# A change to a kernel

A Trainium2 kernel in Tile. Each change is traced through the code before it is run; then its result is given, and at the end why.

## The inputs

From the reference program:

~~~python
D_MODEL = 1024
BATCH = 1
SEQ = 512
DEPTH = 2
DEC_BATCH = 1
DEC_SEQ = 32
PAST_LEN = 256
CHUNK = 64
N_META = 16
N_MIXERS = 2
N_GLA_LAYERS = (DEPTH + 1) // 2
N_MLA_LAYERS = DEPTH // 2
D_FF = 2816
RMS_EPS = 1e-6
GLA_HEADS = 4
GLA_KEY_DIM = D_MODEL // 2
GLA_VALUE_DIM = D_MODEL
GLA_DK = GLA_KEY_DIM // GLA_HEADS
GLA_DV = GLA_VALUE_DIM // GLA_HEADS
GLA_GATE_RANK = 16
GLA_GATE_NORMALIZER = 16.0
GLA_BLOCK = CHUNK
GLA_IN_DIM = 2 * GLA_KEY_DIM + 2 * GLA_VALUE_DIM + GLA_GATE_RANK
MLA_HEADS = 8
MLA_Q_RANK = 384
MLA_KV_RANK = 256
MLA_NOPE = 128
MLA_ROPE = 64
MLA_V = 128
MLA_DOWN_DIM = MLA_Q_RANK + MLA_KV_RANK + MLA_ROPE
ROPE_THETA = 10000.0
Q_BLOCK = 128
kernel_name = "hybrid_gla_mla_macaron_stream_step"
~~~

The reference program's inputs, by name, type and shape:

~~~text
x_prompt: float32 [1, 512, 1024]
x_sample: float32 [1, 32, 1024]
state_gla: float32 [1, 1, 4, 128, 256]
cache_mla_latent: float32 [1, 1, 256, 256]
cache_mla_rope: float32 [1, 1, 256, 64]
meta_tokens: float32 [16, 1024]
ffn1_norm: float32 [2, 1024]
ffn1_w_gate: float32 [2, 1024, 2816]
ffn1_w_up: float32 [2, 1024, 2816]
ffn1_w_down: float32 [2, 2816, 1024]
mix_norm: float32 [2, 1024]
gla_w_in: float32 [1, 1024, 3088]
gla_w_gate_up: float32 [1, 16, 512]
gla_b_gate: float32 [1, 512]
gla_head_norm: float32 [1, 256]
gla_w_out: float32 [1, 1024, 1024]
mla_w_down: float32 [1, 1024, 704]
mla_q_norm: float32 [1, 384]
mla_w_uq: float32 [1, 384, 1536]
mla_kv_norm: float32 [1, 256]
mla_w_uk: float32 [1, 256, 8, 128]
mla_w_uv: float32 [1, 256, 8, 128]
mla_w_out: float32 [1, 1024, 1024]
ffn2_norm: float32 [2, 1024]
ffn2_w_gate: float32 [2, 1024, 2816]
ffn2_w_up: float32 [2, 1024, 2816]
ffn2_w_down: float32 [2, 2816, 1024]
final_norm: float32 [1024]
~~~

## The kernel

This version passes the check below. Parts that the changes do not touch are left out, as marked.

~~~python
from contextlib import ExitStack
from functools import partial
import numpy as np
import concourse.bass as bass
import concourse.tile as tile
from concourse import mybir
from concourse._compat import with_exitstack
F32 = mybir.dt.float32
F32R = mybir.dt.float32r
I32 = mybir.dt.int32
AF = mybir.ActivationFunctionType
ALU = mybir.AluOpType
AX = mybir.AxisListType
PSUM = bass.MemoryType.PSUM
P = 128
D = 1024
ND = D // P
SEQ, LS, META, PAST, CHUNK = 512, 32, 16, 256, 64
T = SEQ + LS + META
TQ = SEQ + LS
KP = META + SEQ
KPAD = KP + 48
KS = PAST + LS
D_FF = 2816
FT = D_FF // P
GROUPS = ((0, 8), (8, 15), (15, 22))
GH, MH = 4, 8
GATE = 16
EPS = 1e-6
HALF_T = ((0, T // 2), (T // 2, T))
HALF_Q = ((0, TQ // 2), (TQ // 2, TQ))
SCALE = (128 + 64) ** -0.5
NEG = -3.0e38
RSQ_MAGIC = float(0x5F3759DF - 2**22 - 2**30)
NORM_COLS = {}
# ... lines 36 to 40 left out
NCOLS = _c
V_COLS = (256 + GATE, 256, 256, 256)
V_PARTS = ((3, 3, 2), (4, 4), (4, 4), (4, 4))
def weight_plan():
    plan = []
    def ffn(i, l):
        for gi, (f0, f1) in enumerate(GROUPS):
            for f in range(f0, f1):
                plan.append((("g", i, l, f), 8))
                plan.append((("u", i, l, f), 8))
            for m in range(ND):
                plan.append((("d", i, l, gi, m), f1 - f0))
    ffn(1, 0)
    for h in range(GH):
        plan.extend((("v", h, j), nk * V_COLS[h] / P) for j, nk in enumerate(V_PARTS[h]))
        plan.append((("q", h), 8))
        plan.append((("k", h), 8))
# ... lines 58 to 78 left out
PLAN, WSIZE = weight_plan()
class Normed(list):
    def __init__(self, net, name, halves):
        self.net, self.w0, self.halves, self.y = net, NORM_COLS[name], halves, None
        self.squared, self.scaled = [0, 0], [False, False]
    def parts(self, m, hf):
        net, nc = self.net, self.net.nc
        c = slice(*self.halves[hf])
        if not self:
            self.extend((net.xtile(), net.xtile()) for _ in range(ND))
            self.y = net.np_.tile([P, T], F32, name="yn", tag="yn")
        hm, w = net.h[:, m, c], net.nv[:, self.w0 + m:self.w0 + m + 1]
        hi, lo = self[m]
        nc.scalar.activation(hi[:, c], hm, AF.Copy, scale=w)
        nc.vector.scalar_tensor_tensor(lo[:, c], hm, w, hi[:, c].bitcast(F32), op0=ALU.mult, op1=ALU.subtract)
    def square(self, hf):
        c0, c1 = self.halves[hf]
        m = self.squared[hf]
        self.net.square(self.net.h[:, m, c0:c1], c1 - c0, hf, m == 0)
        self.squared[hf] += 1
    def __call__(self, m, hf):
        self.parts(m, hf)
        self.square(hf)
    def scale(self, hf):
        c = slice(*self.halves[hf])
        if not self.scaled[hf]:
            while self.squared[hf] < ND:
                self.square(hf)
            self.net.rsqrt_mean(hf, self.y[:, c], c.stop - c.start, D)
            self.scaled[hf] = True
        return self.y[:, c]
class Net:
    def __init__(self, ctx, tc, a):
        self.tc, self.nc, self.a, self.ctx = tc, tc.nc, a, ctx
        E = lambda **k: ctx.enter_context(tc.tile_pool(**k))
# ... lines 114 to 117 left out
        self.ps = E(name="ps", bufs=4, space=PSUM)
        nc = self.nc
        self.h = self.g.tile([P, ND, T], F32, name="h")
        self.nv = self.g.tile([P, NCOLS], F32, name="nv")
        self.ident = self.g.tile([P, P], F32, name="ident")
        self.ones = self.g.tile([P, P], F32, name="ones")
# ... lines 124 to 126 left out
    def bank(self, tag="ps"):
        return self.ps.tile([P, 512], F32, name=tag, tag=tag, bufs=5 if tag == 's' else 3)
    def xtile(self):
        return self.xp.tile([P, T], F32R, name="x", tag="x")
    def split(self, hi, lo, src):
        self.nc.scalar.copy(hi, src)
        self.nc.vector.tensor_tensor(lo, src, hi.bitcast(F32), op=ALU.subtract)
    def load(self, key, pieces=1):
# ... lines 135 to 137 left out
        raw = self.w.tile([P, 8 * P], F32, name="raw", tag="raw", bufs=2)
        hi = self.w.tile([P, 8, P], F32R, name="whi", tag="whi")
        lo = self.w.tile([P, 8, P], F32R, name="wlo", tag="wlo")
# ... lines 141 to 145 left out
        return hi, lo
    def prefetch(self, *keys):
        for key in keys:
            self.early[key] = self.load(key)
    def mm(self, out, w, b0, xs, cols):
        hi, lo = w
        c = slice(*cols)
        n = len(xs)
        pe = self.nc.tensor
        for k, (xh, xl) in enumerate(xs):
            pe.matmul(out, hi[:, b0 + k, :], xh[:, c], start=k == 0, stop=False)
            pe.matmul(out, lo[:, b0 + k, :], xh[:, c], start=False, stop=False)
        for k, (xh, xl) in enumerate(xs):
            pe.matmul(out, hi[:, b0 + k, :], xl[:, c], start=False, stop=k == n - 1)
    def mm3(self, out, a, b, first, last):
        pe = self.nc.tensor
        pe.matmul(out, a[0], b[0], start=first, stop=False)
        pe.matmul(out, a[1], b[0], start=False, stop=False)
        pe.matmul(out, a[0], b[1], start=False, stop=last)
    def square(self, src, n, half, first):
        nc = self.nc
        if first:
            acc = self.np_.tile([P, 280], F32, name="acc", tag="acc")
            self.accs[half] = acc
            nc.scalar.activation(acc[:, :n], src, AF.Square)
        else:
            acc = self.accs[half]
            sq = self.np_.tile([P, 280], F32, name="sq", tag="sq")
            nc.scalar.activation(sq[:, :n], src, AF.Square)
            nc.vector.tensor_tensor(acc[:, :n], acc[:, :n], sq[:, :n], op=ALU.add)
    def rsqrt_mean(self, half, y, n, dim):
        nc = self.nc
        s = self.bank("s")
        nc.tensor.matmul(s[:, :n], self.ones, self.accs[half][:, :n], start=True, stop=True)
        vh = self.np_.tile([P, 280], F32, name="vh", tag="vh", bufs=1)
        t = self.np_.tile([P, 280], F32, name="t", tag="t", bufs=1)
        self.rsqrt(y, s[:, :n], vh[:, :n], t[:, :n], dim)
    def rsqrt(self, y, s, vh, t, dim):
        v, act = self.nc.vector, self.nc.scalar
        v.tensor_scalar(vh, s, -0.5 / dim, -0.5 * EPS, op0=ALU.mult, op1=ALU.add)
        v.tensor_scalar(y.bitcast(I32), vh.bitcast(I32), -0.5, RSQ_MAGIC, op0=ALU.mult, op1=ALU.add)
        for _ in range(3):
            if y.shape[-1] > 1:
                act.activation(t, y, AF.Square)
            else:
                v.tensor_tensor(t, y, y, op=ALU.mult)
            v.tensor_tensor(t, t, vh, op=ALU.mult)
            v.scalar_tensor_tensor(y, t, 1.5, y, op0=ALU.add, op1=ALU.mult)
    def ffn(self, i, l, xs, halves, after):
        nc = self.nc
        with self.tc.tile_pool(name=f"act{i}{l}", bufs=1) as ap, \
                self.tc.tile_pool(name=f"tmp{i}{l}", bufs=3) as tp:
            for gi, (f0, f1) in enumerate(GROUPS):
                acts = [(ap.tile([P, T], F32R, name=f"ah{j}", tag=f"ah{j}"),
                         ap.tile([P, T], F32R, name=f"al{j}", tag=f"al{j}")) for j in range(f1 - f0)]
# ... lines 201 to 203 left out
                L = {}
                for f, hf in order:
# ... lines 206 to 211 left out
                    G = self.bank()
                    U = self.bank("s")
                    self.mm(G[:, :n], wg, 0, xs, halves[hf])
                    sg = tp.tile([P, 280], F32, name="sg", tag="sg")
# ... lines 216 to 220 left out
                    av = tp.tile([P, 280], F32, name="av", tag="av")
# ... lines 222 to 227 left out
                L = {}
                for m, hf in order:
# ... lines 230 to 234 left out
                    Y = self.bank()
# ... lines 236 to 240 left out
    def gla_constants(self, one):
        nc, a = self.nc, self.a
        mask = one.tile([P, T], F32, name="rmask")
        causal = one.tile([P, P], mybir.dt.uint32, name="causal")
        causs = one.tile([48, 48], mybir.dt.uint32, name="causs")
        wgu = one.tile([GATE, 512], F32, name="wgu")
        for t, name in ((wgu, "wgu"), (mask, "rmask"), (causal, "causal"), (causs, "causs")):
            nc.sync.dma_start(t, a[name])
        aTs = [one.tile([P, P], F32, name=f"aT{j}") for j in range(3)]
        aTq = [one.tile([48, 48], F32, name=f"aTq{j}") for j in range(2)]
        for t in aTs + aTq:
            nc.gpsimd.memset(t, 0.0)
        facs = [one.tile([P, 16], F32, name=f"fac{j}") for j in range(2)]
        for t in facs:
            nc.gpsimd.memset(t, 1.0)
        onec = one.tile([P, 1], F32, name="onec")
        nc.gpsimd.memset(onec, 1.0)
        return mask, causal, causs, wgu, aTs, aTq, facs, onec
    def gla(self, xs, after, one, con):
# ... lines 260 to 263 left out
        with ExitStack() as es:
            E = lambda **k: es.enter_context(tc.tile_pool(**k))
# ... lines 266 to 268 left out
            gd = one.tile([GATE, T], F32, name="gd")
            yt = one.tile([P, 5], F32, name="yt")
            npair = 0
            outs = [None] * GH
            def wout(g):
                order = [(m, hf) for m in range(ND) for hf in (0, 1)]
                if g == 1:
                    order = order[:8] + [(m, 0) for m in range(4, 8)] + [(m, 1) for m in range(4, 8)]
                L = {}
                for m, hf in order:
                    if m // 2 not in L:
                        L[m // 2] = self.load(("go", g, m // 2))
                    c0, c1 = HALF_T[hf]
                    Y = self.bank()
                    self.mm(Y[:, :c1 - c0], L[m // 2], 4 * (m % 2), outs[2 * g] + outs[2 * g + 1], (c0, c1))
                    nc.vector.tensor_tensor(self.h[:, m, c0:c1], Y[:, :c1 - c0], self.h[:, m, c0:c1], op=ALU.add)
                    if g == 1:
                        after(m, hf)
            def values(h):
                nv_ = V_COLS[h]
                wv = [self.load(("v", h, j)) for j in range(len(V_PARTS[h]))]
                if h == 0:
                    xs.scale(0)
                    xs.scale(1)
                ks = []
                for w, nk in zip(wv, V_PARTS[h]):
                    wh, wl = (t.rearrange("p a b -> p (a b)") for t in w)
                    ks.extend((wh[:, k * nv_:(k + 1) * nv_], wl[:, k * nv_:(k + 1) * nv_]) for k in range(nk))
                v = two.tile([P, 5, 256], F32, name="v")
                for i in (0, 1, 2, 3, 4) if h == 0 else (4, 0, 1, 2, 3):
                    c0 = i * P
                    c1 = min(c0 + P, T)
                    m = c1 - c0
                    V = self.bank()
                    out = V[:m, :nv_]
                    for (xh, xl), (wh, wl) in zip(xs, ks):
                        nc.tensor.matmul(out, xh[:, c0:c1], wh, start=wh is ks[0][0], stop=False)
                        nc.tensor.matmul(out, xl[:, c0:c1], wh, start=False, stop=False)
                    for (xh, xl), (wh, wl) in zip(xs, ks):
                        nc.tensor.matmul(out, xh[:, c0:c1], wl, start=False, stop=wl is ks[-1][1])
                    y = yt[:m, i:i + 1]
                    if h == 0:
                        tr = self.bank("s")
                        nc.tensor.transpose(tr[:m, :P], xs.y[:, c0:c1], self.ident)
                        nc.scalar.copy(y, tr[:m, 0:1])
                        gt = two.tile([P, GATE], F32, name="gt")
                        nc.scalar.activation(gt[:m], V[:m, 256:nv_], AF.Copy, scale=y)
                    nc.scalar.activation(v[:m, i, :], V[:m, :256], AF.Copy, scale=y)
                    if h == 0:
                        tr = self.bank("s")
                        nc.tensor.transpose(tr[:GATE, :m], gt[:m], self.ident[:m, :m])
                        nc.scalar.copy(gd[:, c0:c1], tr[:GATE, :m])
                return v
            def queries_keys(h):
                qg = two.tile([P, T], F32, name="qg")
                kg = two.tile([P, T], F32, name="kg")
                wq = self.load(("q", h))
                wk = self.load(("k", h))
                for w, dst, s in ((wq, qg, 128 ** -0.5), (wk, kg, 1.0)):
                    for c0, c1 in HALF_T:
                        Q = self.bank()
                        self.mm(Q[:, :c1 - c0], w, 0, xs, (c0, c1))
                        nc.vector.scalar_tensor_tensor(dst[:, c0:c1], Q[:, :c1 - c0], s, xs.y[:, c0:c1],
                                                       op0=ALU.mult, op1=ALU.mult)
                return qg, kg
            def gates(h):
                ab = one.tile([P, T], F32, name="ab")
                mn = one.tile([P, T], F32, name="mn")
                b = nv[:, bg + h:bg + h + 1]
                for c0, c1 in HALF_T:
                    Z = self.bank()
# ... lines 340 to 348 left out
                E1 = two.tile([P, T], F32, name="E1")
                E2 = mn
                E3 = one.tile([P, T], F32, name="E3")
# ... lines 352 to 364 left out
                elab = two.tile([P, 4, 1], F32, name="elab")
# ... lines 366 to 368 left out
            for h in range(GH):
                state = two.tile([P, 256], F32, name="state")
                nc.scalar.dma_start(state, a["state"][h])
                if h == 0:
                    v = values(h)
                    E1, E2, E3, fac, elab = gates(h)
                    qg, kg = queries_keys(h)
                else:
                    E1, E2, E3, fac, elab = gates(h)
                    qg, kg = queries_keys(h)
                    v = values(h)
                kd = two.tile([P, T], F32, name="kd")
                for c0, c1 in HALF_T:
# ... lines 382 to 385 left out
                qS = one.tile([P, T], F32, name="qS")
                nc.gpsimd.tensor_copy(qS[:, SEQ:TQ], qg[:, SEQ:TQ])
                nc.gpsimd.memset(qS[:, TQ:], 0.0)
                kS = one.tile([P, SEQ], F32, name="kS")
# ... lines 390 to 394 left out
                kts = one.tile([48, P], F32, name="kts")
# ... lines 396 to 398 left out
                kt = two.tile([P, 4, P], F32, name="kt")
# ... lines 400 to 404 left out
                ss = two.tile([P, 16], F32, name="ss")
                def head_norm(i, O, m):
                    junk = one.tile([P, 256], F32, name="junk")
                    nc.scalar.activation(junk[:m], O[:m, :256], AF.Square, accum_out=ss[:m, i:i + 1])
                    y = two.tile([P, 1], F32, name="yo", bufs=4)
                    t1 = two.tile([P, 1], F32, name="t1")
                    t2 = two.tile([P, 1], F32, name="t2")
                    self.rsqrt(y[:m], ss[:m, i:i + 1], t1[:m], t2[:m], 256)
                    o = two.tile([P, 256], F32, name="on", bufs=5)
                    nc.scalar.activation(o[:m], O[:m, :256], AF.Copy, scale=y[:m])
                    on.append(o)
                at = aTq[h % 2]
                A = self.bank("s")
                nc.tensor.matmul(A[:48, :48], kg[:, SEQ:T], qg[:, SEQ:T], start=True, stop=True)
                nc.vector.copy_predicated(at, causs, A[:48, :48])
                O = self.bank("s")
# ... lines 421 to 423 left out
                U = self.bank("s")
                nc.tensor.matmul(U[:, :256], kts[LS:48, :], v[LS:48, 4, :], start=True, stop=True)
                S = two.tile([P, 256], F32, name="S", bufs=3)
                nc.scalar.copy(S, U[:, :256])
                U = self.bank("s")
                nc.tensor.matmul(U[:, :256], kts[:LS, :], v[:LS, 4, :], start=True, stop=True)
                Sn = one.tile([P, 256], F32, name="Sn")
                nc.vector.scalar_tensor_tensor(Sn, state, E1[:, TQ - 1:TQ], U[:, :256], op0=ALU.mult, op1=ALU.add)
                nc.scalar.dma_start(a["o_ss"][h], Sn)
                for p in range(4):
                    c0 = p * P
                    A = self.bank("s")
# ... lines 436 to 442 left out
                    O = self.bank("s")
# ... lines 444 to 446 left out
                    U = self.bank("s")
                    nc.tensor.matmul(U[:, :256], kt[:, p, :], v[:, p, :], start=True, stop=True)
                    S2 = two.tile([P, 256], F32, name="S", bufs=3)
                    nc.vector.scalar_tensor_tensor(S2, S, elab[:, p, :], U[:, :256], op0=ALU.mult, op1=ALU.add)
                    S = S2
                nc.scalar.dma_start(a["o_sp"][h], S)
                r = []
                for m in (2 * h, 2 * h + 1):
                    wr = self.load(("r", m))
                    rt = two.tile([P, T], F32, name="r")
                    for c0, c1 in HALF_T:
                        R = self.bank()
# ... lines 459 to 464 left out
                ot = [(op.tile([P, T], F32R, name="o", tag="o"), op.tile([P, T], F32R, name="o", tag="o")) for _ in range(2)]
                for i0, i1, c0, c1 in ((1, 3, 0, 256), (0, 1, SEQ, T), (3, 5, 256, SEQ)):
                    n = c1 - c0
                    for j in range(2):
                        tr = self.bank("s")
                        for i in range(i0, i1):
                            m = 48 if i == 0 else P
                            nc.tensor.transpose(tr[:, (i - i0) * P:(i - i0) * P + m], on[i][:m, j * P:(j + 1) * P],
                                                self.ident[:m, :m])
                        of = two.tile([P, 256], F32, name="of")
# ... lines 475 to 479 left out
    def temp(self, tag):
        return self.np_.tile([P, 280], F32, name=tag, tag=tag, bufs=1 if tag in ("vh", "t", "y") else 2)
    def rope(self, sw, u, dst, src, n, cols):
        nc = self.nc
        c = slice(*cols)
        for i in range(4):
            j = i ^ 1
            nc.scalar.copy(sw[32 * i:32 * i + 32, :n], src[32 * j:32 * j + 32, :n])
        nc.vector.tensor_tensor(u[:, :n], src[:, :n], self.cos[:, c], op=ALU.mult)
        nc.gpsimd.tensor_tensor(sw[:, :n], sw[:, :n], self.sin[:, c], op=ALU.mult)
        nc.vector.tensor_tensor(dst, u[:, :n], sw[:, :n], op=ALU.add)
    def softmax(self, pool, p, parts):
        nc = self.nc
        st = pool.tile([P, 8], F32, name="st", tag="st", bufs=4)
# ... lines 494 to 506 left out
    def mla_constants(self, one):
        nc, a = self.nc, self.a
        r1 = lambda sh, name: one.tile(sh, F32R, name=name)
# ... lines 510 to 515 left out
        self.cos = one.tile([P, T], F32, name="cos")
        self.sin = one.tile([P, T], F32, name="sin")
        nc.scalar.dma_start(self.cos, a["cos"])
        nc.scalar.dma_start(self.sin, a["sin"])
        with self.tc.tile_pool(name="mlc", bufs=1) as tp:
            latT = tp.tile([P, 2, PAST], F32, name="latT")
            lat = tp.tile([P, 2, 256], F32, name="lat")
            rpT = tp.tile([P, PAST], F32, name="rpT")
            zero = tp.tile([P, 2, 48], F32, name="zero")
# ... lines 525 to 534 left out
    def mla(self, xs, after, one, kp, rp, ks, rs, kt, cq):
# ... lines 536 to 538 left out
        with ExitStack() as es:
            E = lambda **k: es.enter_context(tc.tile_pool(**k))
            two = E(name="ml2", bufs=2)
            with tc.tile_pool(name="mlk", bufs=1) as kp:
                ck = kp.tile([P, 2, T], F32, name="ck")
                cn = kp.tile([P, 2, T], F32, name="cn")
                krf = kp.tile([P, T], F32, name="krf")
                cq = kp.tile([P, 3, TQ], F32, name="cq")
# ... lines 547 to 550 left out
                L = [self.load(("wd", 0)), self.load(("wd", 1))]
                xs.scale(0)
                xs.scale(1)
                for hf, (c0, c1) in enumerate(HALF_T):
                    n = c1 - c0
                    for m in range(2):
                        Y = self.bank()
# ... lines 558 to 560 left out
                    y = self.np_.tile([P, 280], F32, name="y", tag="y", bufs=1)
# ... lines 562 to 570 left out
                for hf, (c0, c1) in enumerate(HALF_T):
                    n = c1 - c0
                    Y = self.bank()
# ... lines 574 to 576 left out
                    sw, u = (kp.tile([P, 280], F32, name=x, tag=x, bufs=2) for x in ("sw", "ru"))
# ... lines 578 to 582 left out
                yq = self.np_.tile([P, T], F32, name="yn", tag="yn")
                L = [self.load(("wd", 3 + m)) for m in range(2)]
                for hf, (c0, c1) in enumerate(HALF_Q):
                    n = c1 - c0
                    for m in range(3):
                        if m == 2 and len(L) == 2:
                            L.append(self.load(("wd", 5)))
                        Y = self.bank()
# ... lines 591 to 607 left out
    def attention(self, es, two, cqs, yq, kph, kpl, rph, rpl, ksh, ksl, rsh, rsl, kth, ktl, after):
        nc, tc, a = self.nc, self.tc, self.a
        pe = nc.tensor
        E = lambda **k: es.enter_context(tc.tile_pool(**k))
        at = E(name="at", bufs=1)
        pw = (256, 384, 512, 576)
        pt = [at.tile([P, w], F32, name=f"p{t}") for t, w in enumerate(pw)]
        for t in range(4):
            nc.gpsimd.memset(pt[t][:, META + (t + 1) * P:], 0.0)
        q = {}
        def queries(pr):
            ha, hb = 2 * pr, 2 * pr + 1
            W = {}
            def rotary(c0, c1):
                if "r" not in W:
                    W["r"] = self.load(("qr", pr))
                    W["n"] = self.load(("qn", pr))
                    for h in (ha, hb):
                        q[h] = (self.xtile(), self.xtile(), self.xtile())
                n = c1 - c0
                c = slice(c0, c1)
                Y = self.bank()
                self.mm(Y[:, :n], W["r"], 0, cqs, (c0, c1))
                qf = self.temp("y")
                self.rope(self.temp("sq"), self.temp("acc"), qf[:, :n], Y, n, (c0, c1))
                ra, rb = q[ha][2], q[hb][2]
                nc.scalar.copy(ra[:64, c], qf[:64, :n])
                nc.vector.tensor_tensor(ra[64:, c], qf[:64, :n], ra[:64, c].bitcast(F32), op=ALU.subtract)
                nc.scalar.copy(rb[64:, c], qf[64:, :n])
                nc.vector.tensor_tensor(rb[:64, c], qf[64:, :n], rb[64:, c].bitcast(F32), op=ALU.subtract)
            def plain(j, h, c0, c1):
                n = c1 - c0
                c = slice(c0, c1)
                Y = self.bank()
                self.mm(Y[:, :n], W["n"], 3 * j, cqs, (c0, c1))
                qf = self.temp(("vh", "t")[j])
                nc.vector.tensor_tensor(qf[:, :n], Y[:, :n], yq[:, c], op=ALU.mult)
                self.split(q[h][0][:, c], q[h][1][:, c], qf[:, :n])
            return [f for c in HALF_Q for f in (partial(rotary, *c), partial(plain, 0, ha, *c), partial(plain, 1, hb, *c))]
        oS = {}
        def sample(g):
            flat = lambda t: t.rearrange("p a b -> p (a b)")
            V = {}
            def latent():
                w = self.load(("ukT", g))
                ql = self.bank("s")
                for j in range(4):
                    qh, qlo, _ = q[4 * g + j]
                    for r in range(2):
                        out = ql[:, r * P + j * LS:r * P + (j + 1) * LS]
                        b = 2 * j + r
                        self.mm3(out, (w[0][:, b, :], w[1][:, b, :]), (qh[:, SEQ:TQ], qlo[:, SEQ:TQ]), True, True)
                V["q"] = at.tile([P, 2, P], F32R, name="qlh"), at.tile([P, 2, P], F32R, name="qll")
                self.split(flat(V["q"][0]), flat(V["q"][1]), ql[:, :256])
                V["r"] = at.tile([P, P], F32R, name="qrs")
                for j in range(4):
                    src = q[4 * g + j][2]
                    d = slice(j * LS, (j + 1) * LS)
                    if j % 2 == 0:
                        nc.gpsimd.tensor_copy(V["r"][:, d], src[:, SEQ:TQ].bitcast(F32))
                    else:
                        nc.gpsimd.tensor_copy(V["r"][:64, d], src[64:, SEQ:TQ].bitcast(F32))
                        nc.gpsimd.tensor_copy(V["r"][64:, d], src[:64, SEQ:TQ].bitcast(F32))
            def weights():
                qlh, qll = V["q"]
                s = self.bank("s")
                for r in range(2):
                    self.mm3(s[:, :KS], (qlh[:, r, :], qll[:, r, :]), (ksh[:, r, :], ksl[:, r, :]), r == 0, False)
                pe.matmul(s[:, :KS], V["r"], rsh, start=False, stop=False)
                pe.matmul(s[:, :KS], V["r"][:64, :], rsl[:64, :], start=False, stop=True)
                V["p"] = at.tile([P, KS], F32, name="psm")
                self.softmax(at, V["p"], [(s, KS, 0)])
            def turn():
                p = V["p"]
                tr = self.bank("s")
                for j in range(3):
                    n = min(P, KS - j * P)
                    pe.transpose(tr[:n, j * P:(j + 1) * P], p[:, j * P:j * P + n], self.ident)
                pth, ptl = V["t"] = at.tile([P, 3, P], F32R, name="pth"), at.tile([P, 3, P], F32R, name="ptl")
                self.split(flat(pth[:, :2, :]), flat(ptl[:, :2, :]), tr[:, :256])
                self.split(pth[:LS, 2, :], ptl[:LS, 2, :], tr[:LS, 256:384])
            def mix():
                pth, ptl = V["t"]
                ol = self.bank("s")
                for r in range(2):
                    for j in range(3):
                        n = min(P, KS - j * P)
                        rc = slice(r * P, (r + 1) * P)
                        self.mm3(ol[:, rc], (kth[:n, j, rc], ktl[:n, j, rc]), (pth[:n, j, :], ptl[:n, j, :]), j == 0, j == 2)
                V["o"] = at.tile([P, 2, P], F32R, name="qlh"), at.tile([P, 2, P], F32R, name="qll")
                self.split(flat(V["o"][0]), flat(V["o"][1]), ol[:, :256])
            def out():
                w = self.load(("uv", g))
                olh, oll = V["o"]
                o = self.bank("s")
                for j in range(4):
                    d = slice(j * LS, (j + 1) * LS)
                    for r in range(2):
                        b = 4 * r + j
                        self.mm3(o[:, d], (w[0][:, b, :], w[1][:, b, :]), (olh[:, r, d], oll[:, r, d]), r == 0, r == 1)
                oS[g] = at.tile([P, P], F32, name="oS")
                nc.scalar.copy(oS[g], o[:, :P])
            return [latent, weights, turn, mix, out]
        kt, vt = {}, {}
        def keys(h):
            def half(c0, c1):
                if c0 == 0:
                    kt[h] = two.tile([P, KP], F32R, name="kh", tag="kh"), two.tile([P, KP], F32R, name="kl", tag="kl")
                    W.append(self.load(("uk", h)))
                kh, kl = kt[h]
                Y = self.bank()
                self.mm(Y[:, :c1 - c0], W[0], 0, [(kph[:, r, :], kpl[:, r, :]) for r in range(2)], (c0, c1))
                self.split(kh[:, c0:c1], kl[:, c0:c1], Y[:, :c1 - c0])
            W = []
            return [partial(half, 0, KP // 2), partial(half, KP // 2, KP)]
        def values(pr):
            def piece(i):
                if i == 0:
                    vt[pr] = at.tile([P, 5, 256], F32R, name="vh"), at.tile([P, 5, 256], F32R, name="vl")
                    W.append(self.load(("uvp", pr)))
                vh, vl = vt[pr]
                n = P if i < 4 else 64
                c = slice(i * P, i * P + n)
                Y = self.bank()
                for r in range(2):
                    w = tuple(t[:, 2 * r:2 * r + 2, :].rearrange("p a b -> p (a b)") for t in W[0])
                    self.mm3(Y[:n, :256], (kph[:, r, c], kpl[:, r, c]), w, r == 0, r == 1)
                self.split(vh[:n, i, :], vl[:n, i, :], Y[:n, :256])
            W = []
            return [partial(piece, i) for i in range(5)]
        def scores(h, t):
            (qh, ql, qr), k = q[h], kt[h]
            hi = slice(0, 64) if h % 2 == 0 else slice(64, P)
            n = META + (t + 1) * P
            cols = [(0, n)] if n <= 512 else [(0, 272), (272, n)]
            qc = slice(t * P, (t + 1) * P)
            parts = []
            for c0, c1 in cols:
                s = self.bank("s")
                o = s[:, :c1 - c0]
                kc = slice(c0, c1)
                self.mm3(o, (qh[:, qc], ql[:, qc]), (k[0][:, kc], k[1][:, kc]), True, False)
                pe.matmul(o, qr[:, qc], rph[:, kc], start=False, stop=False)
                pe.matmul(o, qr[hi, qc], rpl[hi, kc], start=False, stop=True)
                parts.append((s, c1 - c0, c0))
            s, m, _ = parts[-1]
            nc.vector.memset(s[:64, m - 64:m], NEG)
            self.softmax(at, pt[t], parts)
        pT = {}
        def transposes(h, t):
            if t == 0:
                pT[h] = (at.tile([P, 4, 512], F32R, name="pTh"), at.tile([P, 4, 512], F32R, name="pTl"),
                         at.tile([64, P], F32R, name="eh"), at.tile([64, P], F32R, name="el"))
            pTh, pTl, eh, el = pT[h]
            nj = min(t + 2, 4)
            tr = self.bank("s")
            for j in range(nj):
                pe.transpose(tr[:, j * P:(j + 1) * P], pt[t][:, j * P:(j + 1) * P], self.ident)
            src = tr[:, :nj * P].rearrange("p (j c) -> p j c", c=P)
            self.split(pTh[:, :nj, t * P:(t + 1) * P], pTl[:, :nj, t * P:(t + 1) * P], src)
            if t == 3:
                tr = self.bank("s")
                pe.transpose(tr[:64, :P], pt[t][:, 512:576], self.ident)
                self.split(eh, el, tr[:64, :P])
        outs = {}
        def weigh(h):
            pTh, pTl, eh, el = pT[h]
            vh, vl = vt[h // 2]
            hc = slice((h % 2) * P, (h % 2) * P + P)
            O = self.bank()
            pe.matmul(O, vh[:, 0, hc], pTh[:, 0, :], start=True, stop=False)
            pe.matmul(O, vl[:, 0, hc], pTh[:, 0, :], start=False, stop=False)
            for j in range(1, 4):
                c = slice(P * (j - 1), 512)
                self.mm3(O[:, c], (vh[:, j, hc], vl[:, j, hc]), (pTh[:, j, c], pTl[:, j, c]), False, False)
            self.mm3(O[:, 384:512], (vh[:64, 4, hc], vl[:64, 4, hc]), (eh, el), False, False)
            pe.matmul(O, vh[:, 0, hc], pTl[:, 0, :], start=False, stop=True)
            oh, ol = self.xtile(), self.xtile()
            self.split(oh[:, :SEQ], ol[:, :SEQ], O)
            outs[h] = oh, ol
        def wout(heads):
            nk = len(heads)
            per = 8 // nk
            W = {}
            def piece(m, hf):
                if not W:
                    for h in heads:
                        j = h % 4
                        self.split(outs[h][0][:, SEQ:TQ], outs[h][1][:, SEQ:TQ], oS[h // 4][:, j * LS:(j + 1) * LS])
                if m // per not in W:
                    W[m // per] = self.load(("mo", heads[0], m // per))
                c0, c1 = HALF_Q[hf]
                Y = self.bank()
                self.mm(Y[:, :c1 - c0], W[m // per], nk * (m % per), [outs[h] for h in heads], (c0, c1))
                nc.vector.tensor_tensor(self.h[:, m, c0:c1], Y[:, :c1 - c0], self.h[:, m, c0:c1], op=ALU.add)
                if heads[-1] == MH - 1:
                    after(m, hf)
            if heads[-1] == MH - 1:
                return [partial(piece, m, hf) for hf in (0, 1) for m in range(ND)]
            return [partial(piece, m, hf) for m in range(ND) for hf in (0, 1)]
        def weave(main, fill):
            n = len(main)
            for i, f in enumerate(main):
                f()
                for g in fill[len(fill) * i // n:len(fill) * (i + 1) // n]:
                    g()
        for f in keys(0) + queries(0):
            f()
        weave([partial(scores, 0, t) for t in range(4)], keys(1) + values(0))
        wo = wout((0, 1)), wout((2, 3))
        fill = [queries(1) + keys(2), sample(0) + keys(3), values(1) + queries(2) + keys(4), keys(5) + wo[0][:8],
                values(2) + queries(3) + keys(6) + wo[0][8:], sample(1) + keys(7), values(3) + wo[1][:8], wo[1][8:]]
        for h in range(MH):
            main = []
            for t in range(4):
                main.append(partial(transposes, h, t))
                if h < MH - 1:
                    main.append(partial(scores, h + 1, t))
            weave(main, fill[h])
            weigh(h)
        for f in wout((4, 5, 6, 7)):
            f()
@with_exitstack
def tile_stream_step(ctx: ExitStack, tc: tile.TileContext, a: dict):
    nc = tc.nc
    net = Net(ctx, tc, a)
    nc.sync.dma_start(net.nv, a["nv"])
    xs = Normed(net, "f1_0", HALF_T)
    nc.scalar.copy(net.ident[:, :8], net.ones[:, :8])
    def x_in(k0, k1, hf):
        c0, c1 = HALF_T[hf]
        nc.sync.dma_start(net.h[:, k0:k1, c0:c1], a["xT"][:, k0:k1, c0:c1])
    def early(key, pieces):
        net.early[key] = net.load(key, pieces)
    x_in(0, 2, 0)
    xs.parts(0, 0)
    xs.parts(1, 0)
    early(("g", 1, 0, 0), 4)
    x_in(2, 8, 0)
    for m in range(2, ND):
        xs.parts(m, 0)
    early(("u", 1, 0, 0), 4)
    early(("g", 1, 0, 1), 2)
    early(("u", 1, 0, 1), 2)
    x_in(0, 4, 1)
    x_in(4, 8, 1)
    for m in range(ND):
        xs.parts(m, 1)
    nc.sync.dma_start(net.ident, a["ident"])
    ys = Normed(net, "mix_0", HALF_T)
    xs2 = Normed(net, "f2_0", HALF_T)
    with tc.tile_pool(name="gl1", bufs=1) as one:
        con = net.gla_constants(one)
        net.ffn(1, 0, xs, HALF_T, ys)
        net.gla(ys, xs2, one, con)
    xs = Normed(net, "f1_1", HALF_T)
    net.ffn(2, 0, xs2, HALF_T, xs)
    ys = Normed(net, "mix_1", HALF_T)
    xs2 = Normed(net, "f2_1", HALF_Q)
    with tc.tile_pool(name="ml1", bufs=1) as one:
        con = net.mla_constants(one)
        net.ffn(1, 1, xs, HALF_T, ys)
        net.mla(ys, xs2, one, *con)
    w0 = NORM_COLS["final"]
    def final(m, hf):
        c0, c1 = HALF_Q[hf]
        n = c1 - c0
        net.square(net.h[:, m, c0:c1], n, hf, m == 0)
        if m == ND - 1:
            y = net.np_.tile([P, 280], F32, name="y", tag="y", bufs=1)
            net.rsqrt_mean(hf, y[:, :n], n, D)
            for k in range(ND):
                nc.vector.scalar_tensor_tensor(net.h[:, k, c0:c1], net.h[:, k, c0:c1], net.nv[:, w0 + k:w0 + k + 1],
                                               y[:, :n], op0=ALU.mult, op1=ALU.mult)
                nc.sync.dma_start(a["o_y"][:, k, c0:c1], net.h[:, k, c0:c1])
    net.ffn(2, 1, xs2, HALF_Q, final)
def _blocks(w, nk):
    return w.reshape(nk, P, -1).transpose(1, 0, 2)
def _pack(i):
    out = np.empty(WSIZE, np.float32)
    w_in, go = i["gla_w_in"][0], i["gla_w_out"][0]
    wd, uq = i["mla_w_down"][0], i["mla_w_uq"][0].reshape(384, MH, 192)
    uk, uv, mo = i["mla_w_uk"][0], i["mla_w_uv"][0], i["mla_w_out"][0]
    for key, (off, n) in PLAN.items():
        t = key[0]
        if t in ("g", "u"):
            w = i[f"ffn{key[1]}_w_{'gate' if t == 'g' else 'up'}"][key[2]]
            b = _blocks(w[:, key[3] * P:(key[3] + 1) * P], 8)
        elif t == "d":
            f0, f1 = GROUPS[key[3]]
            m = key[4]
            b = _blocks(i[f"ffn{key[1]}_w_down"][key[2]][f0 * P:f1 * P, m * P:(m + 1) * P], f1 - f0)
        elif t in ("q", "k", "r"):
            c = {"q": 0, "k": 512, "r": 2048}[t] + key[1] * P
            b = _blocks(w_in[:, c:c + P], 8)
        elif t == "v":
            h, j = key[1:]
            w = w_in[:, 1024 + 256 * h:1280 + 256 * h]
            if h == 0:
                w = np.concatenate([w, w_in[:, 3072:]], 1)
            k0, nk = sum(V_PARTS[h][:j]), V_PARTS[h][j]
            b = w[P * k0:P * (k0 + nk)].reshape(nk, P, -1).transpose(1, 0, 2)
        elif t == "go":
            g, c = key[1:]
            b = go[512 * g:512 * g + 512, 256 * c:256 * c + 256].reshape(4, P, 2, P).transpose(1, 2, 0, 3)
        elif t == "wd":
            m = key[1]
            if m < 2:
                w = wd[:, 384 + m * P:384 + (m + 1) * P]
            elif m == 2:
                w = np.concatenate([wd[:, 640:704], wd[:, 640:704]], 1)
            else:
                w = wd[:, (m - 3) * P:(m - 2) * P]
            b = _blocks(w, 8)
        elif t == "qr":
            b = _blocks(uq[:, 2 * key[1]:2 * key[1] + 2, 128:].reshape(384, P), 3)
        elif t == "qn":
            b = uq[:, 2 * key[1]:2 * key[1] + 2, :128].reshape(3, P, 2, P).transpose(1, 2, 0, 3)
        elif t == "ukT":
            b = uk[:, 4 * key[1]:4 * key[1] + 4, :].reshape(2, P, 4, P).transpose(3, 2, 0, 1)
        elif t == "uk":
            b = uk[:, key[1]].reshape(2, P, P).transpose(1, 0, 2)
        elif t == "uvp":
            b = uv[:, 2 * key[1]:2 * key[1] + 2, :].reshape(2, P, 256).transpose(1, 0, 2)
        elif t == "uv":
            b = uv[:, 4 * key[1]:4 * key[1] + 4, :].reshape(2, P, 4, P).transpose(1, 0, 2, 3)
        else:
            h, c = key[1:]
            nk = 2 if h < 4 else 4
            w = D // (nk // 2 * 2) if nk == 4 else D // 2
            b = mo[P * h:P * (h + nk), w * c:w * c + w].reshape(nk, P, w // P, P).transpose(1, 2, 0, 3)
        out[off:off + P * n] = b.reshape(-1)
    return out
def _cols(v):
    return np.asarray(v).reshape(-1, P).T
def _constants():
    ident = np.eye(P, dtype=np.float32)
    rmask = np.ones((P, T), np.float32)
    rmask[:, :SEQ:CHUNK] = 0
    rmask[:, SEQ] = 0
    rmask[:, TQ] = 0
    j, i = np.arange(P)[:, None], np.arange(P)[None, :]
    causal = ((j <= i) & (j // CHUNK == i // CHUNK)).astype(np.uint32)
    j, i = np.arange(48)[:, None], np.arange(48)[None, :]
    causs = ((j <= i) & ((j < LS) == (i < LS))).astype(np.uint32)
    pos = np.concatenate([META + np.arange(SEQ), PAST + np.arange(LS), np.arange(META)]).astype(np.float32)
    half = 32
    inv = (np.float32(10000.0) ** (-np.arange(half, dtype=np.float32) / np.float32(half))).astype(np.float32)
    ang = (pos[None, :] * inv[:, None]).astype(np.float32).astype(np.float64)
    cos = np.tile(np.cos(ang), (4, 1)).astype(np.float32)
    sin = np.concatenate([-np.sin(ang), np.sin(ang)] * 2).astype(np.float32)
    return dict(ident=ident, rmask=rmask, causal=causal, causs=causs, cos=cos, sin=sin)
_OUTS = {"o_y": (P, ND, TQ), "o_sp": (GH, P, 256), "o_ss": (GH, P, 256), "o_lat": (P, 2, T), "o_rope": (64, T)}
def arrange(inputs):
    i = {k: np.asarray(v) for k, v in inputs.items()}
    x = np.concatenate([i["x_prompt"][0], i["x_sample"][0], i["meta_tokens"]], 0)
    nv = np.concatenate([_cols(i["ffn1_norm"][0]), _cols(i["mix_norm"][0]), _cols(i["ffn2_norm"][0]),
                         _cols(i["ffn1_norm"][1]), _cols(i["mix_norm"][1]), _cols(i["ffn2_norm"][1]),
                         _cols(i["final_norm"]), _cols(i["gla_b_gate"][0]), _cols(i["gla_head_norm"][0]),
                         _cols(i["mla_q_norm"][0]), _cols(i["mla_kv_norm"][0])], 1)
    lat, rp = i["cache_mla_latent"][0, 0], i["cache_mla_rope"][0, 0]
    arrays = dict(
        xT=x.T.reshape(ND, P, T).transpose(1, 0, 2), W=_pack(i), nv=nv,
        wgu=i["gla_w_gate_up"][0],
        state=i["state_gla"][0, 0], latT=lat.T.reshape(2, P, PAST).transpose(1, 0, 2),
        lat=lat.reshape(2, P, 256).transpose(1, 0, 2), rpT=np.concatenate([rp.T, rp.T], 0), **_constants())
    return {k: np.ascontiguousarray(v) for k, v in arrays.items()}
def results(r):
    y = r["o_y"].transpose(1, 0, 2).reshape(D, TQ).T
    lat = r["o_lat"].transpose(1, 0, 2).reshape(256, T).T
    rp = r["o_rope"].T
    prompt = lambda z: np.concatenate([z[TQ:], z[:SEQ]], 0)[None, None]
    f = np.ascontiguousarray
    return (f(y[None, :SEQ]), f(y[None, SEQ:]), f(r["o_sp"][None, None]), f(r["o_ss"][None, None]),
            f(prompt(lat)), f(prompt(rp)), f(lat[None, None, SEQ:TQ]), f(rp[None, None, SEQ:TQ]))
def kernel(**inputs):
    import concourse.bacc as _bacc
    from concourse.bass_utils import run_bass_kernel_spmd as _run
    nc = _bacc.Bacc("TRN2", target_bir_lowering=False, num_devices=1)
    arrays = arrange(inputs)
    aps = {k: nc.dram_tensor(k, v.shape, mybir.dt.from_np(v.dtype), kind="ExternalInput").ap() for k, v in arrays.items()}
    for k, s in _OUTS.items():
        aps[k] = nc.dram_tensor(k, s, F32, kind="ExternalOutput").ap()
    with tile.TileContext(nc) as tc:
        tile_stream_step(tc, aps)
    r = _run(nc, [arrays], core_ids=[0])
    return results({k: np.asarray(r.results[0][k]) for k in _OUTS})
~~~

## The check

Each version is built for the chip and then run in the instruction-level simulator with its race detector on. The run must end, and the outputs must be finite and agree with the reference within bounds. A version can fail by a data race, a semaphore race, a deadlock, NaN or inf, wrong values, a read of memory that it has not written, or a refusal by the build. The simulator fills memory that was never written with NaN and refuses most reads of bytes that still belong to an earlier tile. Tile gives a tile its slot at its first write; tiles of one tag take their slots in the order in which the code first writes them, while other ready work may be reordered; a deadlock over slots is found when the kernel is built.

## Change 1, to the kernel above

~~~diff
--- before.py
+++ after.py
@@ -811,12 +811,16 @@
                 f()
                 for g in fill[len(fill) * i // n:len(fill) * (i + 1) // n]:
                     g()
-        for f in keys(0) + queries(0):
+        v0 = values(0)
+        for f in keys(0) + keys(1) + v0[:2] + queries(0):
             f()
-        weave([partial(scores, 0, t) for t in range(4)], keys(1) + values(0))
+        weave([partial(scores, 0, t) for t in range(4)], v0[2:] + queries(1))
         wo = wout((0, 1)), wout((2, 3))
-        fill = [queries(1) + keys(2), sample(0) + keys(3), values(1) + queries(2) + keys(4), keys(5) + wo[0][:8],
-                values(2) + queries(3) + keys(6) + wo[0][8:], sample(1) + keys(7), values(3) + wo[1][:8], wo[1][8:]]
+        sa, sb = sample(0), sample(1)
+        q2 = queries(2)
+        fill = [keys(2) + q2[:3], sa[:1] + keys(3) + sa[1:2] + q2[3:] + sa[2:3],
+                values(1) + sa[3:4] + keys(4) + sa[4:], keys(5) + wo[0][:8],
+                values(2) + queries(3) + keys(6) + wo[0][8:], sb + keys(7), values(3) + wo[1][:8], wo[1][8:]]
         for h in range(MH):
             main = []
             for t in range(4):
@@ -934,7 +938,7 @@
         else:
             h, c = key[1:]
             nk = 2 if h < 4 else 4
-            w = D // (nk // 2 * 2) if nk == 4 else D // 2
+            w = 8 // nk * P
             b = mo[P * h:P * (h + nk), w * c:w * c + w].reshape(nk, P, w // P, P).transpose(1, 2, 0, 3)
         out[off:off + P * n] = b.reshape(-1)
     return out
~~~

### Trace

1. The hunks in order:
   - `v0 = values(0)` names the five value pieces. The prelude becomes `keys(0) + keys(1) + v0[:2] + queries(0)` (tags `kh`, `kl`, `vh`, `vl`, `x`, `whi`, `wlo`, banks `ps`).
   - The first weave's fill becomes `v0[2:] + queries(1)`.
   - `sample(0)` and `queries(2)` are cut into pieces over `fill[0]` to `fill[2]` (for `sample(0)` tags `qlh`, `qll`, `qrs`, `psm`, `pth`, `ptl`, `oS`, banks `s`; for `queries(2)` tag `x`, banks `ps`; for both `whi`, `wlo`).
   - In `_pack`, `w = 8 // nk * P` replaces the earlier width of the `mo` blocks.

2. `_pack` by number. For nk=2 the old value is 1024 // 2 = 512 and the new one 4 * 128 = 512. For nk=4 the old one is 1024 // (4 // 2 * 2) = 256 and the new one 2 * 128 = 256. The packed bytes are identical.

3. Does any closure vanish or run twice? `weave` takes `fill[len(fill) * i // n : len(fill) * (i + 1) // n]`, which covers the list exactly once.
   - The first weave has 9 fillers over 4 mains: 0:2, 2:4, 4:6, 6:9.
   - h=0 has 2+3 = 5 over 8.
   - h=1 has 1+2+1+3+1 = 8 over 8, one each.
   - h=2 has 5+1+2+1 = 9 over 8.

   `q2[:3]` and `q2[3:]` come from one `queries(2)` call and share its `W`. The same holds for `sa` and its `V`, and for `v0` and its `W`. All five sample stages appear: `sa[:1]`, `sa[1:2]`, `sa[2:3]`, `sa[3:4]`, `sa[4:]`. Coverage is complete.

4. Are values written before they are read? `weigh(0)` reads `vt[0]`; pieces 0 and 1 run in the prelude and 2 to 4 in the first weave, so all five precede it. `piece(0)` creates `vt[0]` and loads `W[0]`, and it comes first. The inputs `kph` and `kpl` are already read by `keys(0)` ahead of it. The second pair's `vh`/`vl` tiles (`at`, bufs=1) are first written at h=2, after `weigh(1)` has been coded, as before. Nothing is read early.

5. Keys: `kh`/`kl` in `two` have two slots. `kt[0]` and `kt[1]` are filled in the prelude. `kt[2]` is written at h=0 and needs `kt[0]` free; its last readers are `scores(0, 0..3)` in the first weave. `kt[3]` at h=1 needs `kt[1]`, read by `scores(1, t)` at h=0. `kt[4]` at h=2 needs `kt[2]`, read by `scores(2, t)` at h=1. Each release precedes the next write in code order, so this tag has no cycle.

6. Queries: `scores(2, t)` at h=1 reads `q[2]`, and `queries(1)` is wholly done in the first weave. `latent` at h=1 reads columns 512:544 of `q[0..3]`. Those belong to the second half, (272, 544), written by the last three closures of `queries(0)` and `queries(1)`, both finished. `q2[:3]` writes columns 0:272 of `q[4]` and `q[5]` at h=0; `q2[3:]` writes 272:544 at h=1. Their first reader is `scores(4, t)` at h=3. The guard `if "r" not in W` keeps the second rotary call from reallocating the tiles. Both halves are covered.

7. Can the longer-lived `x` tiles run out of slots? The size of `xp` is left out, as is the place of `cqs`, taken here as c tiles.
   - In the passing code, at h=4 the fill reaches `queries(3)` with outs of heads 0 to 3 (8), q pair 2 (6) and pair 3 (6): 20 + c. The outs of heads 0 and 1 are still wanted by `wo[0][8:]`.
   - In the new code, at `weigh(0)`, pairs 0, 1 and 2 hold 18 and `outs[0]` 2: 20 + c.

   The peaks match. Equality alone does not prove safety, since scheduling may relieve the old peak with fewer slots, so the release path needs a look.

8. Suppose `outs[0]` must wait. Pair 0's last reader is `latent`, coded first in `fill[1]` after `transposes(1, 0)`. `latent` needs `ukT`, an `s` bank and q pairs 0 and 1, none of which comes from `outs[0]`. `transposes(1, 0)` needs `pT[0]` released by the matmuls of `weigh(0)`, and these write the bank `O`, not the x tiles. The held bank is of tag `ps`, while `latent` uses `s`. So the wait can end by itself and forms no cycle.

9. Weight slots: the bufs of `whi`/`wlo` are left out. In the prelude and first weave `uvp`, `qr` and `qn` are held: three. At h=1 `qr` and `qn` of pair 2 stay while `ukT`, then `uk` of head 3, passes through: three. GLA `values(0)` already needs three weight tiles inside one accumulation into `V`, so at least three slots exist. `uvp` of pair 0 is freed by `v0[4]`, which does not depend on the later loads. The body of `load` is left out; `_pack` writes by key through `PLAN`, so packed offsets do not depend on the reordered calls. No shortage shows.

10. Sample tiles with one buffer: `mix` at h=2 writes a second `qlh`/`qll`, after `weights` at h=1 has read the first. `turn` at h=1 reads `psm` written by `weights`, three closures earlier. `mix` reads `pth`/`ptl` from `turn`. `out` writes `oS[0]` at h=2, and the first reader, the first piece of `wo[0]`, runs at h=3. The next `sample(1)` stays at h=5, together with its existing relation to `wo[1]`. The order holds.

11. PSUM: every moved closure takes a fresh bank, with `ps` at 3 and `s` at 5, eight in all. Accumulating groups stay within one closure, with `start=True` on their first matmul. The Trainium skill's PSUM page says that a `first_mm` clears bits over the whole bank for the quadrants written. In `latent` the eight groups of one bank run one after another and are never resumed, and that body is unchanged. No closure is split in the middle of a group.

12. Temporaries: `temp("y")`, `"vh"` and `"t"` have one buffer and are produced and consumed inside a single closure. `yq` (tag `yn`) is still read by `plain`, now earlier than before. The next `yn` comes with the final `wout`. No engine operand or shape changes.

13. Weighing: every moved read has its writer earlier, and the slot waits traced can all end. The riskiest new access is the early `q2[:3]` allocation, which keeps pair 0 alongside pairs 1 and 2. It is closed by `sa[:1]` at the head of `fill[1]`, the last reader of pair 0. The residual doubt lies in the unseen `xp` size and the body of `load`. The forecast is that the version will pass.

Verdict before the run: it passes the check (chance of passing: 88 in 100).

### Result

The version passed the check.

## Why change 1 passed

A near version deadlocked:

~~~text
DeadlockException: Deadlock detected!
Tile vh_17554 (needed by I-17569, InstTensorCopy from kernel.py::132) is waiting for a slot of tag 'vh' (without tag= or offset=, a tile's tag is its name) of pool 'at' (bufs=1); all of that tag's slots are held by vh_16948.
Tile ps_17608 (needed by I-17609, InstMatmult from kernel.py::162) is waiting for a slot of tag 'ps' (without tag= or offset=, a tile's tag is its name) of pool 'ps' (bufs=3); all of that tag's slots are held by ps_17562, ps_17577, ps_17599.
[cut]
~~~

From that version to this one:

~~~diff
--- before.py
+++ after.py
@@ -819,5 +819,6 @@
         sa, sb = sample(0), sample(1)
         q2 = queries(2)
-        fill = [keys(2) + sa[:1] + keys(3), sa[1:2] + values(1) + sa[2:3] + q2[:3], sa[3:4] + q2[3:] + sa[4:] + keys(4), keys(5) + wo[0][:8],
+        fill = [keys(2) + q2[:3], sa[:1] + keys(3) + sa[1:2] + q2[3:] + sa[2:3],
+                values(1) + sa[3:4] + keys(4) + sa[4:], keys(5) + wo[0][:8],
                 values(2) + queries(3) + keys(6) + wo[0][8:], sb + keys(7), values(3) + wo[1][:8], wo[1][8:]]
         for h in range(MH):
~~~

The weakest place is the one-buffer tag `vh` of pool `at`. `vt[0]` fills its only slot, and the slot's last readers are the matmuls of `weigh(1)`, coded after the weave for h=1. In this version `values(1)` stands first in `fill[2]`, so `piece(0)` of pair 1 first writes `vh` after `weigh(1)`; the slot can be released.

The near version put `values(1)` in `fill[1]`, ahead of `weigh(1)`. Its message says that the new `vh_17554`, needed by a copy, waits for the slot held by `vh_16948`, and that `ps_17608` waits because `ps_17562`, `ps_17577` and `ps_17599` hold all three `ps` banks. Likely the held banks are `Y` of pieces of `values(1)`: each `self.split` into `vh` must run before its `Y` is free. `weigh(1)` needs a later `ps` bank for `O`, so the old `vh` is never released. The message does not name `weigh(1)`.

The rule comes from the code and the message: tiles of one tag are first written in code order, so a tile with one buffer must not be rewritten ahead of its old contents' last reader when that reader needs a bank the rewrite is holding. The parent kernel was protected the same way, with `values(1)` in `fill[2]`.

On a chip. No chip run of this version is shown, and a pass in the simulator leaves that open.

The trace in hindsight. The forecast was right. Step 4 decided it: the second pair's `vh`/`vl` are first written at h=2, after `weigh(1)`, the very order that the near version broke. Step 13 ranked the early `q2[:3]` allocation as riskiest; the message names `vh` and `ps` instead.

One false count, step 10: `psm` "written by `weights`, three closures earlier". In `fill[1]`, `weights` is index 3 and `turn` index 7, so four earlier; the order still holds.

Steps 7 to 9 rest partly on left-out lines: the size of `xp`, the place of `cqs`, the buffers of `whi`/`wlo` and the body of `load`. The pass shows that these slots suffice in the build; it gives no slot count.

To carry over. When filler work is moved between weaves, check for each one-buffer tag whether the last reader of its old tile is coded before the new first write and, if it is not, whether the waiting writer holds PSUM banks that this reader needs.
